# A change to a kernel

A Trainium2 kernel in Tile. Each change is traced through the code before it is run; then its result is given, and at the end why.

## The reference

~~~python
import numpy as np
def setup_inputs():
    batch, dim = 1024, 4096
    return {
        "x": np.random.randn(batch, dim).astype(np.float32),
        "y": np.random.randn(batch, dim).astype(np.float32),
        "axis": -1,
    }
def reference(x: np.ndarray, y: np.ndarray, axis: int) -> np.ndarray:
    return np.sum(np.abs(x - y), axis=axis).astype(np.float32)
import numpy as _np_drawn
_drawn = setup_inputs
def setup_inputs():
    _np_drawn.random.seed(254050287)
    return _drawn()
~~~

## The kernel

This version passes the check below.

~~~python
from contextlib import ExitStack
import concourse.bass as bass
import concourse.tile as tile
from concourse import mybir
from concourse._compat import with_exitstack
F32 = mybir.dt.float32
ABS = mybir.ActivationFunctionType.Abs
AX = mybir.AxisListType.X
F32 = mybir.dt.float32
ABS = mybir.ActivationFunctionType.Abs
AX = mybir.AxisListType.X
PIECES = [1728, 1024, 640, 384, 320]
HALVES = [2048, 2048]
class Entry:
    def __init__(self, nc):
        self.nc = nc
        self.rest = []
        hook = nc.inst_callbacks[-1]
        here = nc.cur_bb.bb.name
        done = []
        def closing(ins):
            if done or nc.cur_bb.bb.name == here or ins.engine != mybir.EngineType.Pool:
                return
            mine = [x.opcode for x in nc.cur_bb.bb.instructions if x.engine == mybir.EngineType.SP]
            if mine.count("EventSemaphore") < 2:
                return
            done.append(ins)
            for x in self.rest:
                nc.cur_bb.bb.instructions.append(x)
        nc.remove_inst_callback(hook)
        nc.push_inst_callback(closing)
        nc.push_inst_callback(hook)
    def put(self, emit, before=None):
        nc = self.nc
        hook = nc.inst_callbacks[-1]
        lower = nc._always_lower_symbolic_ap
        nc.remove_inst_callback(hook)
        nc._always_lower_symbolic_ap = False
        n = len(nc.cur_bb.bb.instructions)
        try:
            emit()
        finally:
            nc._always_lower_symbolic_ap = lower
            nc.push_inst_callback(hook)
        here = nc.cur_bb.bb.instructions
        main = nc.main_func.blocks[0].instructions
        while len(here) > n:
            mine = here.pop(n)
            if before is None:
                self.rest.append(mine)
            else:
                first = next(i for i, x in enumerate(main) if x.engine == mine.engine and x.opcode == before)
                main.insert(first, mine)
@with_exitstack
def kernel_body(ctx, tc, x, y, axis, out):
    nc = tc.nc
    P = nc.NUM_PARTITIONS
    R, C = x.shape
    K = R // P
    xr = x.rearrange("(p k) c -> p k c", p=P, k=K)
    yr = y.rearrange("(p k) c -> p k c", p=P, k=K)
    orr = out.rearrange("(p k) -> p k", p=P, k=K)
    assert sum(PIECES) == C and sum(HALVES) == C
    n_part = len(PIECES) - 1
    n2 = len(HALVES)
    H = K // 2
    entry = Entry(nc)
    put = entry.put
    def sbuf(name, shape):
        return nc.alloc_sbuf_tensor(name, shape, F32, align_bytes=256).ap()
    xa = sbuf("xa_rows", [P, H, C])
    xb = sbuf("xb_rows", [P, H, C])
    yb = sbuf("yb_rows", [P, H, C])
    ro = sbuf("ro_sums", [P, K])
    half = sbuf("half_sums", [P, 2, n2])
    absd = nc.alloc_psum_tensor("abs_piece", [P, C], F32).ap()
    last = sbuf("last_piece", [P, n_part + PIECES[-1]])
    s_first = nc.alloc_semaphore("s_first")
    s_xb = nc.alloc_semaphore("s_xb")
    s_row = [nc.alloc_semaphore(f"s_row{k}") for k in range(H - 1)]
    s_piece = [nc.alloc_semaphore(f"s_piece{i}") for i in range(len(PIECES))]
    s_sub = nc.alloc_semaphore("s_sub")
    s_act = nc.alloc_semaphore("s_act")
    s_end = nc.alloc_semaphore("s_end")
    s_out = nc.alloc_semaphore("s_out")
    for r in (slice(0, 1), slice(1, H)):
        put(lambda: nc.sync.dma_start(out=xa[:, r, :], in_=xr[:, r, :]).then_inc(s_first, 16), before="Drain")
    put(lambda: nc.scalar.dma_start(out=yb, in_=yr[:, 0:H, :]).then_inc(s_first, 16), before="UnconditionalBranch")
    put(lambda: nc.sync.dma_start(out=xb[:, 0:H - 1, :], in_=xr[:, H:K - 1, :]).then_inc(s_xb, 16))
    for k in range(H - 1):
        put(lambda: nc.sync.wait_ge(s_sub, k + 1))
        put(lambda: nc.sync.dma_start(out=yb[:, k, :], in_=yr[:, H + k, :]).then_inc(s_row[k], 16))
    o = 0
    for i, w in enumerate(PIECES):
        c = slice(o, o + w)
        put(lambda: nc.sync.dma_start(out=xb[:, H - 1, c], in_=xr[:, K - 1, c]).then_inc(s_piece[i], 16))
        if i == 0:
            put(lambda: nc.sync.wait_ge(s_sub, H))
        put(lambda: nc.sync.dma_start(out=yb[:, H - 1, c], in_=yr[:, K - 1, c]).then_inc(s_piece[i], 16))
        o += w
    count = [0, 0]
    def sub(tx, ty, waits):
        for s, v in waits:
            put(lambda: nc.vector.wait_ge(s, v))
        put(lambda: nc.vector.tensor_sub(out=tx, in0=tx, in1=ty).then_inc(s_sub, 1))
        count[0] += 1
    def take_back(waits):
        for s, v in waits:
            put(lambda: nc.vector.wait_ge(s, v).then_inc(s, -v))
    def absum(tx, to, sem, out=None):
        put(lambda: nc.scalar.wait_ge(s_sub, count[0]))
        put(lambda: nc.scalar.activation(tx if out is None else out, tx, ABS, accum_out=to).then_inc(sem, 1))
        count[1] += sem is s_act
    for k in range(H):
        sub(xa[:, k, :], yb[:, k, :], [(s_first, 48)] if k == 0 else [])
        absum(xa[:, k, :], ro[:, k:k + 1], s_act)
    take_back([(s_first, 48)])
    sub(xb[:, 0, :], yb[:, 0, :], [(s_xb, 16), (s_row[0], 16)])
    absum(xb[:, 0, :], ro[:, H:H + 1], s_act)
    take_back([(s_xb, 16), (s_row[0], 16)])
    for k in (1, 2):
        o = 0
        for i, w in enumerate(HALVES):
            c = slice(o, o + w)
            sub(xb[:, k, c], yb[:, k, c], [(s_row[k], 16)] if i == 0 else [])
            absum(xb[:, k, c], half[:, k - 1, i:i + 1], s_act)
            o += w
        take_back([(s_row[k], 16)])
    done56 = count[1]
    o = 0
    for i, w in enumerate(PIECES):
        c = slice(o, o + w)
        tx, ty = xb[:, H - 1, c], yb[:, H - 1, c]
        if i == 2:
            put(lambda: nc.vector.wait_ge(s_act, done56))
            put(lambda: nc.vector.reduce_sum(out=ro[:, K - 3:K - 1], in_=half, axis=AX).then_inc(s_end, 1))
        if i < n_part:
            sub(tx, ty, [(s_piece[i], 32)])
            absum(tx, last[:, i:i + 1], s_end, absd[:, c])
        else:
            put(lambda: nc.vector.wait_ge(s_piece[i], 32))
            put(lambda: nc.vector.tensor_sub(out=last[:, n_part:n_part + w], in0=tx, in1=ty).then_inc(s_end, 1))
            put(lambda: nc.vector.wait_ge(s_end, n_part + 2))
            put(lambda: nc.vector.reduce_sum(out=ro[:, K - 1:K], in_=last, axis=AX, apply_absolute_value=True).then_inc(s_end, 1))
        o += w
    take_back([(s, 32) for s in s_piece] + [(s_act, done56), (s_sub, count[0])])
    done = n_part + 3
    put(lambda: nc.sync.wait_ge(s_end, done))
    put(lambda: nc.sync.dma_start(out=orr, in_=ro).then_inc(s_out, 16))
    put(lambda: nc.sync.wait_ge(s_end, done).then_inc(s_end, -done))
    put(lambda: nc.sync.wait_ge(s_out, 16).then_inc(s_out, -16))
_INS = ['x', 'y', 'axis']
_OUTS = [((1024,), 'float32')]
_NUMBERS = {'axis': -1}
def kernel(**inputs):
    import numpy as _np
    import concourse.bacc as _bacc
    import concourse.tile as _tile
    from concourse import mybir as _mybir
    from concourse.bass_utils import run_bass_kernel_spmd as _run
    nc = _bacc.Bacc("TRN2", target_bir_lowering=False, num_devices=1)
    arrays, args = {}, []
    for name in _INS:
        if name in _NUMBERS:
            args.append(_NUMBERS[name])
            continue
        a = _np.ascontiguousarray(inputs[name])
        if a.dtype.kind in "iu":
            a = a.astype(_np.int64)
        arrays[f"in_{name}_dram"] = a
        args.append(nc.dram_tensor(f"in_{name}_dram", a.shape, _mybir.dt.from_np(a.dtype), kind="ExternalInput").ap())
    for i, (shape, dtype) in enumerate(_OUTS):
        dt = _mybir.dt.from_np(_np.dtype(dtype))
        args.append(nc.dram_tensor(f"out_{i}_dram", shape, dt, kind="ExternalOutput").ap())
    with _tile.TileContext(nc) as tc:
        kernel_body(tc, *args)
    r = _run(nc, [arrays], core_ids=[0])
    got = tuple(r.results[0][f"out_{i}_dram"] for i in range(len(_OUTS)))
    return got[0]
~~~

## The check

Each version is built for the chip and then run in the instruction-level simulator with its race detector on. The run must end, and the outputs must be finite and agree with the reference within bounds. A version can fail by a data race, a semaphore race, a deadlock, NaN or inf, wrong values, a read of memory that it has not written, or a refusal by the build. The simulator fills memory that was never written with NaN and refuses most reads of bytes that still belong to an earlier tile. Tile gives a tile its slot at its first write; tiles of one tag take their slots in the order in which the code first writes them, while other ready work may be reordered; a deadlock over slots is found when the kernel is built. The race detector takes semaphore waits and drains, with what follows from them, as order. Queue order serves between TensorE's matmuls and transposes, except in the row-tile case below; on another engine it does not order a compute instruction's write after an earlier compute instruction's read, whatever the distance. It also counts as data races, when nothing orders them, two engines on one PSUM bank and 32-partition quadrant, reads included; two matmuls from different row tiles of one tiling mode into one bank and quadrant; and two Pool instructions in which different Q7 cores both read or both write the same 16 partitions, the cores being counted from each operand's start partition. A wait on an engine's compute instruction covers its earlier compute instructions. Most reads of SBUF or PSUM bytes last written under another tensor's name are refused, padding included.

## Change 1, to the kernel above

~~~diff
--- before.py
+++ after.py
@@ -10,7 +10,7 @@
 ABS = mybir.ActivationFunctionType.Abs
 AX = mybir.AxisListType.X
 PIECES = [1728, 1024, 640, 384, 320]
-HALVES = [2048, 2048]
+HALF = 2048
 class Entry:
     def __init__(self, nc):
         self.nc = nc
@@ -60,9 +60,8 @@
     xr = x.rearrange("(p k) c -> p k c", p=P, k=K)
     yr = y.rearrange("(p k) c -> p k c", p=P, k=K)
     orr = out.rearrange("(p k) -> p k", p=P, k=K)
-    assert sum(PIECES) == C and sum(HALVES) == C
+    assert sum(PIECES) == C and 2 * HALF == C
     n_part = len(PIECES) - 1
-    n2 = len(HALVES)
     H = K // 2
     entry = Entry(nc)
     put = entry.put
@@ -72,8 +71,8 @@
     xb = sbuf("xb_rows", [P, H, C])
     yb = sbuf("yb_rows", [P, H, C])
     ro = sbuf("ro_sums", [P, K])
-    half = sbuf("half_sums", [P, 2, n2])
-    absd = nc.alloc_psum_tensor("abs_piece", [P, C], F32).ap()
+    half = sbuf("half_sums", [P, K - 1, 2])
+    dif = nc.alloc_psum_tensor("differences", [P, C], F32).ap()
     last = sbuf("last_piece", [P, n_part + PIECES[-1]])
     s_first = nc.alloc_semaphore("s_first")
     s_xb = nc.alloc_semaphore("s_xb")
@@ -88,62 +87,59 @@
     put(lambda: nc.scalar.dma_start(out=yb, in_=yr[:, 0:H, :]).then_inc(s_first, 16), before="UnconditionalBranch")
     put(lambda: nc.sync.dma_start(out=xb[:, 0:H - 1, :], in_=xr[:, H:K - 1, :]).then_inc(s_xb, 16))
     for k in range(H - 1):
-        put(lambda: nc.sync.wait_ge(s_sub, k + 1))
+        put(lambda: nc.sync.wait_ge(s_sub, 2 * (k + 1)))
         put(lambda: nc.sync.dma_start(out=yb[:, k, :], in_=yr[:, H + k, :]).then_inc(s_row[k], 16))
     o = 0
     for i, w in enumerate(PIECES):
         c = slice(o, o + w)
         put(lambda: nc.sync.dma_start(out=xb[:, H - 1, c], in_=xr[:, K - 1, c]).then_inc(s_piece[i], 16))
         if i == 0:
-            put(lambda: nc.sync.wait_ge(s_sub, H))
+            put(lambda: nc.sync.wait_ge(s_sub, 2 * H))
         put(lambda: nc.sync.dma_start(out=yb[:, H - 1, c], in_=yr[:, K - 1, c]).then_inc(s_piece[i], 16))
         o += w
     count = [0, 0]
-    def sub(tx, ty, waits):
+    def sub(to, tx, ty, waits):
         for s, v in waits:
             put(lambda: nc.vector.wait_ge(s, v))
-        put(lambda: nc.vector.tensor_sub(out=tx, in0=tx, in1=ty).then_inc(s_sub, 1))
+        put(lambda: nc.vector.tensor_sub(out=to, in0=tx, in1=ty).then_inc(s_sub, 1))
         count[0] += 1
     def take_back(waits):
         for s, v in waits:
             put(lambda: nc.vector.wait_ge(s, v).then_inc(s, -v))
-    def absum(tx, to, sem, out=None):
+    def absum(out, tx, to, sem, before=0):
+        if before:
+            put(lambda: nc.scalar.wait_ge(s_act, before))
         put(lambda: nc.scalar.wait_ge(s_sub, count[0]))
-        put(lambda: nc.scalar.activation(tx if out is None else out, tx, ABS, accum_out=to).then_inc(sem, 1))
+        put(lambda: nc.scalar.activation(out, tx, ABS, accum_out=to).then_inc(sem, 1))
         count[1] += sem is s_act
-    for k in range(H):
-        sub(xa[:, k, :], yb[:, k, :], [(s_first, 48)] if k == 0 else [])
-        absum(xa[:, k, :], ro[:, k:k + 1], s_act)
-    take_back([(s_first, 48)])
-    sub(xb[:, 0, :], yb[:, 0, :], [(s_xb, 16), (s_row[0], 16)])
-    absum(xb[:, 0, :], ro[:, H:H + 1], s_act)
-    take_back([(s_xb, 16), (s_row[0], 16)])
-    for k in (1, 2):
-        o = 0
-        for i, w in enumerate(HALVES):
-            c = slice(o, o + w)
-            sub(xb[:, k, c], yb[:, k, c], [(s_row[k], 16)] if i == 0 else [])
-            absum(xb[:, k, c], half[:, k - 1, i:i + 1], s_act)
-            o += w
-        take_back([(s_row[k], 16)])
-    done56 = count[1]
+    for k in range(K - 1):
+        tx = xa[:, k, :] if k < H else xb[:, k - H, :]
+        ty = yb[:, k % H, :]
+        come = [(s_first, 48)] if k == 0 else [(s_xb, 16), (s_row[0], 16)] if k == H else [(s_row[k - H], 16)] if k > H else []
+        for i in range(2):
+            c = slice(i * HALF, (i + 1) * HALF)
+            free = [(s_act, count[1] - 1)] if count[1] > 1 else []
+            sub(dif[:, c], tx[:, c], ty[:, c], (come if i == 0 else []) + free)
+            absum(dif[:, c], dif[:, c], half[:, k, i:i + 1], s_act)
+        take_back(come)
+    halves = count[1]
     o = 0
     for i, w in enumerate(PIECES):
         c = slice(o, o + w)
         tx, ty = xb[:, H - 1, c], yb[:, H - 1, c]
         if i == 2:
-            put(lambda: nc.vector.wait_ge(s_act, done56))
-            put(lambda: nc.vector.reduce_sum(out=ro[:, K - 3:K - 1], in_=half, axis=AX).then_inc(s_end, 1))
+            put(lambda: nc.vector.wait_ge(s_act, halves))
+            put(lambda: nc.vector.reduce_sum(out=ro[:, 0:K - 1], in_=half, axis=AX).then_inc(s_end, 1))
         if i < n_part:
-            sub(tx, ty, [(s_piece[i], 32)])
-            absum(tx, last[:, i:i + 1], s_end, absd[:, c])
+            sub(tx, tx, ty, [(s_piece[i], 32)])
+            absum(dif[:, c], tx, last[:, i:i + 1], s_end, halves - 1 if i == 0 else halves)
         else:
             put(lambda: nc.vector.wait_ge(s_piece[i], 32))
             put(lambda: nc.vector.tensor_sub(out=last[:, n_part:n_part + w], in0=tx, in1=ty).then_inc(s_end, 1))
             put(lambda: nc.vector.wait_ge(s_end, n_part + 2))
             put(lambda: nc.vector.reduce_sum(out=ro[:, K - 1:K], in_=last, axis=AX, apply_absolute_value=True).then_inc(s_end, 1))
         o += w
-    take_back([(s, 32) for s in s_piece] + [(s_act, done56), (s_sub, count[0])])
+    take_back([(s, 32) for s in s_piece] + [(s_act, halves), (s_sub, count[0])])
     done = n_part + 3
     put(lambda: nc.sync.wait_ge(s_end, done))
     put(lambda: nc.sync.dma_start(out=orr, in_=ro).then_inc(s_out, 16))
~~~

### Trace

1. Hunks in order.
- `HALVES` becomes `HALF = 2048`; the assert follows; `n2` goes.
- `half` grows to [128, 7, 2]; the PSUM tensor `absd` becomes `dif`, still [128, 4096] fp32.
- The SP waits on `s_sub` become `2*(k+1)` and `2*H`.
- `sub` takes an output `to`; `absum` takes `out` and an optional wait `s_act >= before`.
- Rows 0..6 run as two halves: VectorE subtracts into `dif[:, c]`, ScalarE takes Abs in place into `half[:, k, i]`; a `free` wait on `s_act` is added.
- Tail: the reduce covers `ro[:, 0:7]`; piece activations write `dif[:, c]` behind `before` waits; the last `take_back` uses `halves`.

2. Numbers. R=1024, K=8, H=4, n_part=4. `dif` is 16 KiB per partition, all 8 banks: columns 0..2047 are banks 0-3, columns 2048..4095 banks 4-7. The Trainium skill, "PSUM — Partial Sum Buffer", allows VectorE and ScalarE writes to PSUM in 4-byte dtypes and at most one PSUM tensor input on VectorE. `tensor_sub` has two SBUF inputs from partition 0 and an fp32 PSUM output; the activation reads and writes fp32 PSUM from one engine. Its free size 2048 is under the 4K PSUM limit of ScalarE. These operands are legal. `half` grows by 40 bytes per partition.

3. Main loop, j = 2k+i = 0..13. Before step j, `count[1]` = j. Sub j waits `s_act >= j-1` when j > 1, and activation j waits `s_sub >= j+1`.
- j=0: waits `s_first >= 48`, writes banks 0-3; activation 0 waits `s_sub >= 1`.
- j=1: no `free` wait, writes banks 4-7, untouched so far; activation 0 may run alongside on banks 0-3.
- j=2: `s_act >= 1`, activation 0 complete, then banks 0-3 are rewritten.
- j=8 (k=4): `s_xb`, `s_row[0]`, `s_act >= 7`: activation 6 complete, the last user of banks 0-3.
- j=13: `s_act >= 12`: activation 11 complete, banks 4-7.
Can both engines meet on a bank? Sub j overlaps at most activation j-1, of the other parity, because activation j needs sub j and activation j-2 is waited for. `free` closes it. Sub j after sub j-2 and activation j after activation j-2 are ordered through the same chain.

4. Reload of `yb`. The subs of row k are numbers 2k and 2k+1, so `s_sub >= 2*(k+1)` gives 2, 4, 6 for rows 0..2, and `2*H` = 8 for row 3. Each value is reached after both readers of the old row. Rows 4..6 read `yb[:, k%4]` = 0, 1, 2 behind `s_row[0..2] >= 16`. Row 5 and 6 reads of `xb` follow the `s_xb` wait earlier on VectorE's stream.

5. `take_back(come)`. For k=0 it follows both subs and lowers `s_first` by 48; k=1..3 have empty lists; k=4 lowers `s_xb` and `s_row[0]`; k=5, 6 lower `s_row[1]`, `s_row[2]`. Each of these semaphores has VectorE as its only waiter, and each wait is for the full total, so the decrement follows every increment and wait.

6. Can the new waits be met by different increments? Only ScalarE increments `s_act`, 14 times; only VectorE increments `s_sub`, 14 + 4 = 18 times. Every value names one instruction. ScalarE waiting on its own `s_act` waits for instructions already issued, which can complete.

7. Tail. `halves` = 14. Piece columns: 0..1727, 1728..2751, 2752..3391, 3392..3775, and 3776..4095 handled in `last`.
- Piece 0: sub in place on `xb[:, 3, 0:1728]`; the activation waits `s_act >= 13` (activation 12, last user of banks 0-3) and `s_sub >= 15`, which covers all 14 VectorE writes to `dif`. It writes banks 0-3.
- Piece 1: columns 1728..2751 reach banks 3-5; `s_act >= 14` covers activation 13 on banks 4-7. Its columns are disjoint from piece 0's, and the shared bank 3 is touched by ScalarE alone.
- Pieces 2, 3: the same wait, `s_sub >= 17`, 18.
VectorE never touches PSUM after sub 13, so the tail holds no two-engine bank pair.

8. `half`. All 14 entries are written by `accum_out`; the reduce waits `s_act >= 14` and writes `ro[:, 0:7]`, shape [128, 7] from [128, 7, 2] along X. `ro[:, 7]` comes from the last reduce. All 8 columns are written. The two halves of a row sum to the row's total of absolute differences.

9. `s_end` counts. Increments: 4 piece activations, the `half` reduce, the last sub, the last reduce: 7 = `done`. The wait `s_end >= n_part + 2` = 6 needs all six increments that can precede it, since the seventh comes after; SP's 7 needs all. Neither value is ambiguous.

10. Final `take_back` lowers `s_act` by 14 and `s_sub` by 18. New question: ScalarE now waits on `s_act` (13, 14, 14, 14); is the decrement ordered after those waits? Each precedes a piece activation on ScalarE's stream, each such activation increments `s_end`, and VectorE's `wait_ge(s_end, 6)` needs all four before the `take_back`. That line closes it, and equally ScalarE's waits on `s_sub` up to 18. SP's waits on `s_sub` (2, 4, 6, 8) precede DMAs whose completions VectorE awaits through `s_row` and `s_piece`. VectorE's own `free` waits sit earlier on its stream. The amounts equal the totals of step 6.

11. Deadlock? SP waits for `s_sub >= 8`, needing subs 0..7, which need only `s_first` and activations 0..5. Sub 8 needs `s_row[0]`, issued after `s_sub >= 2`. The piece 0 `xb` DMA precedes the wait for 8, the `yb` DMA follows it; `s_piece[0] >= 32` is needed only after sub 13. No cycle forms.

12. Unwritten reads. `dif` is now read: activation j reads exactly the 2048 columns sub j wrote under the same name. `xa` and `xb` rows 0..2 are only read after their loads. The removed in-place subs and the `done56` wait have their counterparts in steps 3 and 8. Activation 13 and piece 0's activation are ScalarE neighbours on disjoint columns and disjoint accumulator targets.

13. Weighing. No fault was found on any schedule. The riskiest new access is VectorE's write of `dif[:, c]` over banks that ScalarE read and wrote two steps earlier, closed by `free = [(s_act, count[1] - 1)]`; next comes the `s_act` decrement against ScalarE's new waits, closed by `wait_ge(s_end, n_part + 2)`. The residual risk is a build refusal of the multi-bank PSUM operands. The version is expected to pass.

Verdict before the run: it passes the check (chance of passing: 88 in 100).

### Result

The version passed the check. It also gave the right result on a Trainium2 chip.

## Why change 1 passed

A near version failed with a data race:

~~~text
PsumBankConflict: PSUM bank conflict (core 0): DVE WRITE(differences) and the earlier Activation WRITE(differences) both use PSUM bank 7, partitions 0-31, and nothing orders them: the earlier instruction is Activation instruction #18 and engine DVE is only synchronized with Activation instructions through #15.
Prior Instruction I-154 : ACT Activation wait:S[s_sub]>=17 out=[dt.float32@differences_set+3072:[[4096, 128], [1, 640]], dt.float32@last_piece_set+2:[[324, 128], [1, 1]]] in=[dt.float32@differences_set+3072:[[4096, 128], [1, 640]], 0, 1, 0] func=ActivationFunctionType.Abs  update:S[s_end]++1
[cut]
~~~

From that version to this one (the hunks that bear on the fault; one other is left out):

~~~diff
--- before.py
+++ after.py
@@ -99,15 +99,17 @@
         o += w
     count = [0, 0]
-    def sub(tx, ty, c, waits):
+    def sub(to, tx, ty, waits):
         for s, v in waits:
             put(lambda: nc.vector.wait_ge(s, v))
-        put(lambda: nc.vector.tensor_sub(out=dif[:, c], in0=tx, in1=ty).then_inc(s_sub, 1))
+        put(lambda: nc.vector.tensor_sub(out=to, in0=tx, in1=ty).then_inc(s_sub, 1))
         count[0] += 1
     def take_back(waits):
         for s, v in waits:
             put(lambda: nc.vector.wait_ge(s, v).then_inc(s, -v))
-    def absum(c, to, sem):
+    def absum(out, tx, to, sem, before=0):
+        if before:
+            put(lambda: nc.scalar.wait_ge(s_act, before))
         put(lambda: nc.scalar.wait_ge(s_sub, count[0]))
-        put(lambda: nc.scalar.activation(dif[:, c], dif[:, c], ABS, accum_out=to).then_inc(sem, 1))
+        put(lambda: nc.scalar.activation(out, tx, ABS, accum_out=to).then_inc(sem, 1))
         count[1] += sem is s_act
     for k in range(K - 1):
@@ -118,20 +120,18 @@
             c = slice(i * HALF, (i + 1) * HALF)
             free = [(s_act, count[1] - 1)] if count[1] > 1 else []
-            sub(tx[:, c], ty[:, c], c, (come if i == 0 else []) + free)
-            absum(c, half[:, k, i:i + 1], s_act)
+            sub(dif[:, c], tx[:, c], ty[:, c], (come if i == 0 else []) + free)
+            absum(dif[:, c], dif[:, c], half[:, k, i:i + 1], s_act)
         take_back(come)
     halves = count[1]
-    o, q = 0, 0
+    o = 0
     for i, w in enumerate(PIECES):
         c = slice(o, o + w)
         tx, ty = xb[:, H - 1, c], yb[:, H - 1, c]
         if i == 2:
+            put(lambda: nc.vector.wait_ge(s_act, halves))
             put(lambda: nc.vector.reduce_sum(out=ro[:, 0:K - 1], in_=half, axis=AX).then_inc(s_end, 1))
         if i < n_part:
-            q = HALF if i == 1 else q
-            d = slice(q, q + w)
-            sub(tx, ty, d, [(s_piece[i], 32)] + ([(s_act, halves - 1 + i)] if i < 2 else []))
-            absum(d, last[:, i:i + 1], s_end)
-            q += w
+            sub(tx, tx, ty, [(s_piece[i], 32)])
+            absum(dif[:, c], tx, last[:, i:i + 1], s_end, halves - 1 if i == 0 else halves)
         else:
             put(lambda: nc.vector.wait_ge(s_piece[i], 32))
~~~

The weak place is the PSUM tensor `dif`, now written by both VectorE and ScalarE. The deciding rule is in the Trainium skill, "PSUM — Partial Sum Buffer": two engines on one bank and quadrant collide even at disjoint columns. The message applies the same rule.

In the main loop the halves are whole banks, 0-3 and 4-7. `free = [(s_act, count[1] - 1)]` holds sub j until activation j-2, the last user of its banks, is complete.

The tail pieces do not end on 512-column boundaries. There `sub(tx, tx, ty, [(s_piece[i], 32)])` keeps VectorE in SBUF, so only ScalarE touches `dif`. `wait_ge(s_act, before)` orders those writes after the main loop's activations on the same columns.

The near version had `sub(tx, ty, d, ...)` write `dif[:, d]` in the tail. Its prior instruction (`s_sub>=17`, offset 3072, 640 columns) is piece 2's activation: columns 3072..3711, banks 6 and 7. The VectorE write is cut from the message; it is likely piece 3's sub, columns 3712..4095, bank 7. That sub waited only on `s_piece[3]`, since the `s_act` wait was added for `i < 2` alone and piece activations increment `s_end`. What that version does on a chip is not run.

The trace in hindsight. The forecast was right. Step 7 decided it: "VectorE never touches PSUM after sub 13" is the property that the near version lacked, and step 3 closed the main loop through `free`. Step 13 ranked the main-loop rewrite of `dif` as the riskiest access, while the near version failed in the tail, on a bank shared by neighbouring pieces. The result settles the one open doubt: the build accepts the multi-bank PSUM operands of `tensor_sub` and the activation.

To carry over. When a change has VectorE and ScalarE alternate on slices of one fp32 PSUM tensor, convert every slice to banks of 512 columns, the uneven tail pieces included. For each bank that two slices share, find either a single engine on it or a semaphore wait between the two engines.
